# A change to a kernel

A Trainium2 kernel in raw Bass. Each change is traced through the code before it is run; then its result is given, and at the end why.

## The inputs

From the reference program:

~~~python
D_MODEL = 1024
BATCH = 1
SEQ = 512
DEPTH = 1
CONV_WIDTH = D_MODEL
CONV_K = 3
HEAD_DIM = 64
N_Q_HEADS = 8
N_KV_HEADS = 2
GQA_GROUP = N_Q_HEADS // N_KV_HEADS
WINDOW = 128
BLOCK = WINDOW
ROPE_THETA = 10000.0
Q_WIDTH = N_Q_HEADS * HEAD_DIM
KV_WIDTH = N_KV_HEADS * HEAD_DIM
D_FF = 2816
FFN_CONV_K = 3
EPS = 1e-5
IN_SIZES = (CONV_WIDTH, CONV_WIDTH, CONV_WIDTH, Q_WIDTH, KV_WIDTH, KV_WIDTH, D_MODEL, D_MODEL)
IN_WIDTH = sum(IN_SIZES)
IN_SPLITS = tuple(int(c) for c in np.cumsum(IN_SIZES)[:-1])
N_SB_HEADS = 8
N_FOX_HEADS = 8
SB_WIDTH = N_SB_HEADS * HEAD_DIM
FOX_WIDTH = N_FOX_HEADS * HEAD_DIM
MIX_WIDTH = SB_WIDTH + FOX_WIDTH
IN_WIDTH_2 = 3 * SB_WIDTH + 3 * FOX_WIDTH + N_FOX_HEADS
BLOCK_Q = 128
N_MOD = 9
EPS_2 = 1e-6
_drawn_inputs = setup_inputs
def setup_inputs(seed=0):
    out = dict(first_inputs(seed))
    for name, value in second_inputs(seed + 1).items():
        if name != "x":
            out[name + "_2"] = value
    return out
def setup_inputs(seed=0):
    import zlib
    import numpy as np
    out = dict(_drawn_inputs(seed))
    spreads = {}
    factors = {'b_attn_out': 4.341,
     'sinks': 5.548,
     'norm_ffn_w': 3.777,
     'ffn_conv_b': 5.4,
     'b_mod_2': 3.639,
     'g_ffn1_2': 6.342,
     'g_mix_2': 4.565,
     'g_q_2': 8.0,
     'g_k_2': 8.0,
     'g_ffn2_2': 7.942}
    for name, (base, spread) in spreads.items():
        noise = np.random.default_rng([zlib.crc32(name.encode()), seed]).standard_normal(out[name].shape)
        drawn = base * np.exp(spread * noise) if base else spread * noise
        out[name] = jnp.asarray(drawn.astype(out[name].dtype))
    for name, factor in factors.items():
        out[name] = (out[name] * factor).astype(out[name].dtype)
    return out
~~~

## The kernel

This version passes the check below. Parts that the changes do not touch are left out, as marked.

~~~python
from contextlib import ExitStack, contextmanager
import numpy as np
import concourse.bass as bass
from concourse import mybir
from concourse.alu_op_type import AluOpType as ALU
ACT = mybir.ActivationFunctionType
F32 = mybir.dt.float32
F32R = mybir.dt.float32r
I32 = mybir.dt.int32
AX_X = mybir.AxisListType.X
P = 128
SEQ = 512
TB = SEQ // P
D_MODEL = 1024
KC = D_MODEL // P
HEAD_DIM = 64
D_FF = 2816
FF_TILES = D_FF // P
FF_PARTS = (8, 8, 6)
assert sum(FF_PARTS) == FF_TILES
N_SWA_HEADS = 8
IN1 = dict(cb=0, cc=1024, cx=2048, q=3072, k=3584, v=3712, gc=3840, ga=4864)
IN2 = dict(sq=0, sk=512, sv=1024, fq=1536, fk=2048, fv=2560, ff=3072)
N_FOX = 8
N_MOD = 9
EPS1 = 1e-5
EPS2 = 1e-6
# ... lines 28 to 34 left out
CUT_SLOTS = 2
# ... lines 36 to 76 left out
    def now(self, signal, offset=0):
        return Point(signal, signal.total, signal.body + offset, self.loop)
    def wait(self, eng, *points):
        for p in points:
            if p is not None:
                self._queue(eng).append(("wait", p))
# ... lines 83 to 130 left out
VEC = {}
# ... lines 132 to 134 left out
        VEC[_name] = _r
# ... lines 136 to 155 left out
def two_blocks(nc, d, out):
    ctx = ExitStack()
    with ctx:
        def sb(name, shape, dt=F32, stack=ctx):
            return stack.enter_context(nc.sbuf_tensor(name, shape, dt))
# ... lines 161 to 166 left out
        w_hi = [sb(f"w_hi{n}", [P, KC, P], F32R) for n in range(CUT_SLOTS)]
        w_lo = [sb(f"w_lo{n}", [P, KC, P], F32R) for n in range(CUT_SLOTS)]
        x = sb("x", [P, KC, SEQ])
        vec = sb("vec", [P, 3 * P])
# ... lines 171 to 173 left out
        ones = sb("ones", [P, P])
# ... lines 175 to 180 left out
        sink_c = sb("sink_c", [P, N_SWA_HEADS])
        bf_c = sb("bf_c", [P, N_FOX])
        mod = sb("mod", [P, N_MOD * KC])
        gains = sb("gains", [P, 6 * KC])
# ... lines 185 to 187 left out
        t_a = [sb(f"t_a{n}", [P, SEQ + 2]) for n in range(2)]
# ... lines 189 to 196 left out
            y_lo = sb("y_lo", [P, KC, SEQ], F32R, r1)
            ctx.push(r1.pop_all())
        with ExitStack() as r2:
            x_in = sb("x_in", [P, TB, D_MODEL], F32, r2)
            vec_rows = sb("vec_rows", [P, 3, P], F32, r2)
        with ExitStack() as r2:
            mod_raw_v = [sb(f"mod_raw_v{n}", [P, KC, P], F32, r2) for n in range(2)]
            mod_raw = [sb(f"mod_raw{n}", [P, KC, P], F32, r2) for n in range(2)]
        with ExitStack() as r2:
            sq, sk = (sb(n, [P, KC // 2, SEQ], F32, r2) for n in ("sq", "sk"))
            nf_hi = sb("nf_hi", [N_FOX, SEQ], F32R, r2)
            nf_lo = sb("nf_lo", [N_FOX, SEQ], F32R, r2)
            f_hi = sb("f_hi", [P, 2, SEQ], F32R, r2)
            f_lo = sb("f_lo", [P, 2, SEQ], F32R, r2)
        with ExitStack() as r2:
            g_conv = sb("g_conv", [P, KC, SEQ], F32, r2)
# ... lines 213 to 219 stand in the diff
        with ExitStack() as r3:
            o_hi = sb("o_hi", [P, KC // 2, SEQ], F32R, r3)
            o_lo = sb("o_lo", [P, KC // 2, SEQ], F32R, r3)
        with ExitStack() as r3:
            q_hi = sb("q_hi", [P, 2, SEQ], F32R, r3)
            q_lo = sb("q_lo", [P, 2, SEQ], F32R, r3)
            v_hi = sb("v_hi", [P, TB, 2, P], F32R, r3)
            v_lo = sb("v_lo", [P, TB, 2, P], F32R, r3)
            k_hi = sb("k_hi", [P, SEQ], F32R, r3)
            k_lo = sb("k_lo", [P, SEQ], F32R, r3)
            att_a = sb("att_a", [P, TRI], F32, r3)
            att_b = sb("att_b", [P, TRI], F32, r3)
            p_hi = sb("p_hi", [P, TRI], F32R, r3)
            p_lo = sb("p_lo", [P, TRI], F32R, r3)
            ctx.push(r3.pop_all())
        ps = ctx.enter_context(nc.psum_tensor("ps", [P, 8, SEQ], F32))
# ... lines 236 to 243 left out
        unit_done = signal("unit_done")
        bank_free = [signal(f"bank_free{n}") for n in range(2)]
        x_landed, const_landed, vec_landed = signal("x_landed"), signal("const_landed"), signal("vec_landed")
        pos_landed, row_landed = signal("pos_landed"), signal("row_landed")
        mod_in = [signal(f"mod_in{n}") for n in range(2)]
        mod_in_v = [signal(f"mod_in_v{n}") for n in range(2)]
        mod_taken_v = [signal(f"mod_taken_v{n}") for n in range(2)]
        out_written = signal("out_written")
        pr = Program(signals, const_landed)
        do, wait, now = pr.do, pr.wait, pr.now
        S, A, V, G, T = "sync", "scalar", "vector", "gpsimd", "tensor"
        def a_fn(out_, in_, func, bias=0.0, scale=1.0, accum=None, sig=act):
            def fn(e, i):
                o, n, b, s, ac = (f(i) if callable(f) else f for f in (out_, in_, bias, scale, accum))
                kw = {"accum_out": ac} if ac is not None else {}
                return e.activation(o, n, func, bias=b, scale=s, **kw)
            return do(A, fn, sig)
        def v_tt(out_, a, b, op, sig=dve, eng=V):
            def fn(e, i):
                o, p_, q_ = (f(i) if callable(f) else f for f in (out_, a, b))
                return e.tensor_tensor(o, p_, q_, op)
            return do(eng, fn, sig)
        def v_ts(out_, a, s1, op0, s2=None, op1=None, sig=dve, eng=V):
            def fn(e, i):
                o, p_, c1, c2 = (f(i) if callable(f) else f for f in (out_, a, s1, s2))
                return e.tensor_scalar(o, p_, c1, c2, op0, op1) if op1 is not None else e.tensor_scalar(o, p_, c1, None, op0)
            return do(eng, fn, sig)
        def v_stt(out_, a, s, b, op0, op1, sig=dve):
            def fn(e, i):
                o, p_, c, q_ = (f(i) if callable(f) else f for f in (out_, a, s, b))
                return e.scalar_tensor_tensor(out=o, in0=p_, scalar=c, in1=q_, op0=op0, op1=op1)
            return do(V, fn, sig)
        def copy(eng, out_, in_, sig):
            def fn(e, i):
                o, n = (f(i) if callable(f) else f for f in (out_, in_))
                return e.activation(o, n, ACT.Copy) if eng == A else e.tensor_copy(o, n)
            return do(eng, fn, sig)
        def memset(eng, t, v, sig):
            return do(eng, lambda e, i: e.memset(t, v), sig)
        def dma(eng, dst, src, sig):
            def fn(e, i):
                return e.dma_start(dst(i) if callable(dst) else dst, src(i) if callable(src) else src)
            return do(eng, fn, sig, 16)
        def mm(out_, lhsT, rhs, start, stop=True, sig=None, skip=False):
            return do(T, lambda e, i: e.matmul(out_, lhsT, rhs, start=start, stop=stop, skip_group_check=skip), sig)
        def transpose(out_, in_, n, sig=None):
            return do(T, lambda e, i: e.transpose(out_, in_, consts[0:n, C_IDENT:C_IDENT + n]), sig)
        def three(out_, left, right, start, stop, sig=None, skip=False):
            mm(out_, left[0], right[0], start, skip, skip=skip and not start)
            mm(out_, left[0], right[1], False, skip, skip=skip)
            return mm(out_, left[1], right[0], False, stop or skip, sig, skip=skip)
        def vcol(name, k=0):
            return lambda i: col(vec, VEC[name] + (k(i) if callable(k) else k))
        def f32(t):
            return t.bitcast(F32)
        ring = {"u": 0, "lead": CUT_SLOTS}
        def strip(w, column, k0=0, n_k=KC):
            v = w.rearrange("(k p) n -> p k n", p=P)
            def at(i):
                c = column(i) if callable(column) else column
                return v[:, k0:k0 + n_k, c:c + P] if isinstance(c, int) else v[:, k0:k0 + n_k, bass.ds(c, P)]
            return at
        def cut(v):
            slot, c = v % RAW_SLOTS, v % CUT_SLOTS
            wait(A, now(raw_in[slot], 16))
            if v >= CUT_SLOTS:
                wait(A, now(unit_done))
# ... lines 311 to 317 stand in the diff
            if u >= RAW_SLOTS:
                wait(S, now(lo_cut, 1 - RAW_SLOTS - ring["lead"]))
            dma(S, w_raw[slot][:, 0:n_k, :], src, raw_in[slot])
            wait(T, now(lo_cut, 1 - ring["lead"]))
            if u >= 2:
# ... lines 323 to 344 stand in the diff
            else:
                ring["lead"] -= 1
            return b, last
        def rounds(n):
            @contextmanager
            def loop():
                u0 = ring["u"]
                with pr.rounds(n):
                    yield
                body = ring["u"] - u0
                assert body % RAW_SLOTS == 0
                ring["u"] += (n - 1) * body
            return loop()
        def bank(b):
            return ps[:, b, :]
        dma(S, consts[:, :], d["consts"], const_landed)
        x_tok = d["x"][0].rearrange("(t p) n -> p t n", p=P)
        for tb in range(TB):
            dma(S, x_in[:, tb, :], x_tok[:, tb, :], x_landed)
        for t, tile in enumerate(VEC_TILES):
            for name, n in tile:
                r = VEC[name] - t * P
                src = d[name]
                flat = src.rearrange(" ".join("abcd"[:len(src.shape)]) + " -> (" + " ".join("abcd"[:len(src.shape)]) + ")") \
                    if len(src.shape) > 1 else src
                dma(A, vec_rows[r:r + n, t, :], flat.rearrange("(r p) -> r p", p=P), vec_landed)
        pos32 = t_a[0][:, 2:2 + SEQ]
        dma(A, pos32.bitcast(I32), d["positions"].broadcast_to([P, SEQ]), pos_landed)
        dma(A, sink_c[:, :], d["sinks"].broadcast_to([P, N_SWA_HEADS]), row_landed)
        dma(A, bf_c[:, :], d["b_f_2"].broadcast_to([P, N_FOX]), row_landed)
        memset(G, ones[:, :], 1.0, pool)
        ones_set = memset(G, t_a[0][:, 0:2], 0.0, pool)
        memset(G, t_a[1][:, 0:2], 0.0, pool)
        for t in (q_hi, q_lo, v_hi, v_lo):
            zeros_set = memset(G, f32(t[:]), 0.0, pool)
        wait(V, now(const_landed))
        wait(V, ones_set)
        copy(V, ident_r[:, :], ident, dve)
        copy(V, mask_win[:, 0:P], consts[:, C_LE:C_LE + P], dve)
        copy(V, mask_win[:, P:2 * P], consts[:, C_GT:C_GT + P], dve)
        v_ts(mask_first[:, 0:P], ones[:, :], MASKED, ALU.mult)
        copy(V, mask_first[:, P:2 * P], consts[:, C_GT:C_GT + P], dve)
        copy(V, tri_neg[:, :], consts[:, C_TRIN:C_TRIN + P], dve)
        v_ts(ones_neg[:, :], ones[:, :], -1.0, ALU.mult)
        copy(V, ones_r[:, :], ones[:, :], dve)
        memset(V, ssum[:, :], 0.0, dve)
        consts_cut = now(dve)
        wait(T, now(const_landed))
        wait(T, now(x_landed))
        x_ready = []
        for c in range(KC):
            b = 2 + c % 4
            if c >= 4:
                wait(T, x_ready[c - 4])
            for tb in range(TB):
                t = transpose(ps[:, b, tb * P:(tb + 1) * P], x_in[:, tb, c * P:(c + 1) * P], P, pe if tb == TB - 1 else None)
            wait(A, t)
            x_ready.append(copy(A, x[:, c, :], bank(b), act))
        def add_square(c, s, x_done, first=False):
            wait(A, x_done)
            wait(A, now(dve))
            sq_done = a_fn(t_b[s][:, :], lambda i: one(x, c(i) if callable(c) else c), ACT.Square)
            wait(V, sq_done)
            wait(V, now(dve))
            if first:
                return copy(V, ssum[:, :], t_b[s][:, :], dve)
            return v_tt(ssum[:, :], ssum[:, :], t_b[s][:, :], ALU.add)
        ssum_cleared = now(dve)
        def sum_squares(chunk):
            squared, added = [], []
            for c in range(KC + 1):
                if c < KC:
# ... lines 417 to 419 left out
                    squared.append(a_fn(t_b[c % 2][:, :], x[:, c, :], ACT.Square))
                if c >= 1:
                    wait(V, squared[c - 1])
                    if c == 1:
                        wait(V, ssum_cleared)
                        added.append(copy(V, ssum[:, :], t_b[0][:, :], dve))
                    else:
                        wait(V, added[-1])
                        added.append(v_tt(ssum[:, :], ssum[:, :], t_b[(c - 1) % 2][:, :], ALU.add))
            return added[-1]
        wait(T, now(vec_landed))
        for t, rows in enumerate(VEC_ROWS):
            tr = transpose(ps[:, 6, t * P:t * P + rows], vec_rows[0:rows, t, :], rows, pe)
        wait(V, tr)
        for t, rows in enumerate(VEC_ROWS):
            vec_done = copy(V, vec[:, t * P:t * P + rows], ps[:, 6, t * P:t * P + rows], dve)
# ... lines 436 to 442 stand in the diff
            wait(A, now(dve))
            r = a_fn(rstd[:, :], bank(bank_), ACT.Ln, bias=eps_col(eps), scale=1.0 / n)
            wait(A, r)
            return a_fn(rstd[:, :], rstd[:, :], ACT.Exp, scale=-0.5)
        eps_at = {EPS1: 0, EPS2: 1}
        memset(G, small[:, 0:1], EPS1, pool)
        eps_set = memset(G, small[:, 1:2], EPS2, pool)
# ... lines 450 to 458 stand in the diff
            pending = []
            def low(c, hi):
                wait(V, hi)
                if shift is None:
                    ready[c] = v_tt(u_lo[:, c, :], t_b[c % 2][:, :], f32(u_hi[:, c, :]), ALU.subtract)
                else:
                    ready[c] = v_stt(u_lo[:, c, :], t_b[c % 2][:, :], shift(c), f32(u_hi[:, c, :]), ALU.add, ALU.subtract)
            wait(V, rstd_done)
            for c in range(KC):
                if len(pending) == 2:
                    low(*pending.pop(0))
                    wait(V, ready[c - 2])
                t = v_stt(t_b[c % 2][:, :], x[:, c, :], gain(c), rstd[:, :], ALU.mult, ALU.mult)
                wait(A, t)
                hi = a_fn(u_hi[:, c, :], t_b[c % 2][:, :], ACT.Identity, bias=shift(c) if shift else 0.0)
                pending.append((c, hi))
            for args in pending:
                low(*args)
            return ready
        for v in range(CUT_SLOTS):
            cut(v)
        ready = norm(lambda c: vcol("norm_mix_w", c), None, EPS1, ssum_done)
        u_act = (u_hi, u_lo)
        w1 = d["w_in"][0]
        def b_in(section, tile=0):
            base = IN1[section] // P
            return vcol("b_in", (lambda i: base + tile(i)) if callable(tile) else base + tile)
        ang, rnd, cos_t, sin_t = att_a[:, 0:SEQ], att_a[:, SEQ:2 * SEQ], att_b[:, 0:SEQ], att_b[:, SEQ:2 * SEQ]
        wait(V, now(pos_landed))
        p0 = copy(V, ang, pos32.bitcast(I32), dve)
        wait(V, p0)
        p0 = v_ts(ang, ang, consts[:, C_FREQ:C_FREQ + 1], ALU.mult)
        for table, turn, add in ((sin_t, 0.0, 0.0), (cos_t, 0.25, TWO_PI / 4)):
            wait(V, now(dve))
            v_ts(rnd, ang, 1.0 / TWO_PI, ALU.mult, turn, ALU.add)
            wait(V, now(dve))
            v_ts(rnd, rnd, ROUND, ALU.add)
            wait(V, now(dve))
            v_ts(rnd, rnd, ROUND, ALU.subtract)
            wait(V, now(dve))
            v_stt(table, rnd, -PI_A, ang, ALU.mult, ALU.add)
            wait(V, now(dve))
            v_stt(table, rnd, -PI_B, table, ALU.mult, ALU.add)
            wait(V, now(dve))
            if add:
                v_ts(table, table, add, ALU.add)
                wait(V, now(dve))
            t = v_ts(table, table, 3.141592, ALU.min, -3.141592, ALU.max)
            wait(A, t)
# ... lines 508 to 514 stand in the diff
            r = mm(bank(4 + c % 2), consts[:, C_ROT:C_ROT + P], dst, True, True, pe)
            wait(V, r)
            wait(V, tables_done)
            s = v_tt(t_b[0][:, :], bank(4 + c % 2), sin_t, ALU.mult)
            t = v_tt(t_b[1][:, :], dst, cos_t, ALU.mult)
            wait(V, t)
            r = v_tt(dst, t_b[0][:, :], t_b[1][:, :], ALU.add)
            wait(V, r)
            return r
        raws = []
        for c in range(5):
            b, done = unit(strip(w1, IN1["q"] + c * P), u_act, ready=ready if c == 0 else None)
            dst = q1[:, c, :] if c < 4 else k1[:, 0, :]
            wait(A, done)
# ... lines 529 to 540 stand in the diff
        wait(A, t)
        copy(A, k1[:, 0, :], bank(2), act)
        k_done = copy(A, k1[:, 1, :], bank(3), act)
        SCALE = HEAD_DIM ** -0.5
        def stage_q_k(q_src, k_src):
            for n in range(2):
                rows = slice(HEAD_DIM * n, HEAD_DIM * (n + 1))
                a_fn(q_hi[rows, n, :], lambda i, r=rows: q_src(i)[r, :], ACT.Copy, scale=SCALE)
                wait(V, now(act))
                v_stt(q_lo[rows, n, :], lambda i, r=rows: q_src(i)[r, :], SCALE, f32(q_hi[rows, n, :]), ALU.mult, ALU.subtract)
            kh = copy(A, k_hi[:, :], k_src, act)
            wait(V, kh)
            return v_tt(k_lo[:, :], k_src, f32(k_hi[:, :]), ALU.subtract)
        def stage_v(v_src):
            for n in range(2):
                cols = slice(HEAD_DIM * n, HEAD_DIM * (n + 1))
                vh = copy(A, v_hi[:, :, n, cols], lambda i, n=n: v_src(i, n), act)
                wait(V, vh)
                v_cut = v_tt(v_lo[:, :, n, cols], lambda i, n=n: v_src(i, n), f32(v_hi[:, :, n, cols]), ALU.subtract)
            return v_cut
        def stage(q_src, k_src, v_src, sources):
# ... lines 562 to 564 left out
            wait(A, zeros_set)
            return stage_q_k(q_src, k_src), stage_v(v_src)
        W_BANK = (2, 3)
        W_N = 2 * P
        O_BANK = AUX
        def win_scores(n, k_cut):
            wait(T, k_cut)
            for b in range(TB):
                reg = ps[:, W_BANK[b // 2], (b % 2) * W_N:(b % 2 + 1) * W_N]
                ks = slice(max(b - 1, 0) * P, (b + 1) * P)
                mm(reg, ident_r[:, :], (mask_win if b else mask_first)[:, :], True, False)
                own = reg if b else reg[:, P:W_N]
                bs = slice(b * P, (b + 1) * P)
                s = three(own, (q_hi[:, n, bs], q_lo[:, n, bs]), (k_hi[:, ks], k_lo[:, ks]), False, True,
                          pe if b == TB - 1 else None)
            return s
        def win_softmax(n, head, scores):
            mx, nm, den, es = small[:, 4:8], small[:, 8:12], small[:, 12:16], small[:, 16:20]
            sink = lambda i: col(sink_c, head(i))
            s4 = ps[:, W_BANK[0]:W_BANK[1] + 1, :].rearrange("p b (h n) -> p (b h) n", n=W_N)
# ... lines 585 to 587 left out
            m2 = v_ts(nm, mx, sink, ALU.max, -1.0, ALU.mult)
            wait(A, m2)
            for b in range(TB):
                reg = ps[:, W_BANK[b // 2], (b % 2) * W_N:(b % 2 + 1) * W_N]
                a_fn(att_a[:, b * W_N:(b + 1) * W_N], reg, ACT.Exp, bias=nm[:, b:b + 1], accum=den[:, b:b + 1])
            ex = a_fn(es, nm, ACT.Exp, bias=sink)
            wait(V, ex)
            v_tt(den, den, es, ALU.add)
# ... lines 596 to 598 left out
            for b in range(TB):
                w = att_a[:, b * W_N:(b + 1) * W_N]
                r = v_ts(w, w, den[:, b:b + 1], ALU.mult)
            return r
        def win_transpose(probs):
            wait(T, probs)
            for j in range(TB):
                for b in range(j, min(j + 2, TB)):
                    src = att_a[:, b * W_N + (0 if b > j else P):b * W_N + (P if b > j else W_N)]
                    at = (j % 2) * W_N + (b - j) * P
                    t = transpose(ps[:, 4 + j // 2, at:at + P], src, P, pe)
            return t
        def cut_from_banks(pieces, transposed):
            wait(A, transposed)
            cuts = []
            for b, at, n in pieces:
                h = copy(A, p_hi[:, at:at + n], ps[:, b, 0:n], act)
                wait(V, h)
                cuts.append(v_tt(p_lo[:, at:at + n], ps[:, b, 0:n], f32(p_hi[:, at:at + n]), ALU.subtract))
            return cuts
        def win_values(n, p_cut, v_cut):
            wait(T, p_cut[-1])
            wait(T, v_cut)
            for j in range(TB):
                w = min(2, TB - j) * P
                at = j * W_N
                o = three(ps[:, O_BANK, j * P:j * P + w], (v_hi[:, j, n, :], v_lo[:, j, n, :]),
                          (p_hi[:, at:at + w], p_lo[:, at:at + w]), n == 0 and j == 0, True,
                          pe if j == TB - 1 else None, skip=True)
            return o
        w_sources = (now(dve), now(act), now(bank_free[1]), now(bank_free[0]), k_done, v_done)
        TAP = KC
        def conv(dst, src, w_col, bias=None):
            v_ts(dst, src[:, 2:2 + SEQ], w_col(2), ALU.mult, *(() if bias is None else (bias, ALU.add)))
            wait(V, now(dve))
            v_stt(dst, src[:, 1:1 + SEQ], w_col(1), dst, ALU.mult, ALU.add)
            wait(V, now(dve))
            return v_stt(dst, src[:, 0:SEQ], w_col(0), dst, ALU.mult, ALU.add)
        with rounds(4):
            st, y_cuts = {}, [None, None]
            last_round = now(dve)
            for j in range(2):
                tile = lambda i, j=j: i * 2 + j
                for s, sec in enumerate(("cc", "cx", "cb", "gc")):
                    step = 4 * j + s
                    if step == 0:
                        st["k"], st["v"] = stage(
                            lambda i: one(q1, i), lambda i: one(k1, i // 2),
                            lambda i, n: v1[:, :, bass.ds((i // 2) * HEAD_DIM, HEAD_DIM)], w_sources)
                    if step == 1:
# ... lines 649 to 660 left out
                    if step == 5:
                        o = win_values(1, st["c"], st["v"])
                        wait(A, o)
                        copy(A, lambda i: one(q1, i), bank(O_BANK), act)
                    b, done = unit(strip(w1, lambda i, sec=sec, j=j: i * (2 * P) + (IN1[sec] + j * P)), u_act)
                    y = t_b[j]
                    if sec == "cc":
                        wait(A, done)
                        wait(A, last_round)
                        cc = a_fn(y[:, :], bank(b), ACT.Identity, bias=b_in("cc", tile), sig=bank_free[b])
                    elif sec == "cx":
                        wait(V, done)
                        wait(V, cc)
                        wait(V, now(dve))
                        cx = v_stt(t_a[j][:, 2:2 + SEQ], bank(b), b_in("cx", tile), y[:, :], ALU.add, ALU.mult, bank_free[b])
                        wait(V, cx)
                        cv = conv(y[:, :], t_a[j], lambda tap, t=tile: vcol("conv_mix_w", lambda i: tap * TAP + t(i)))
                    elif sec == "cb":
                        wait(V, done)
                        wait(V, cv)
                        yb = v_stt(y[:, :], bank(b), b_in("cb", tile), y[:, :], ALU.add, ALU.mult, bank_free[b])
# ... lines 682 to 685 left out
                    else:
                        wait(A, done)
# ... lines 688 to 698 left out
        with rounds(2):
            for c in range(4):
                tile = lambda i, c=c: i * 4 + c
                b, done = unit(strip(d["w_conv_out"][0], lambda i, c=c: i * (4 * P) + c * P), y_act,
                               ready=chunks_ready(y_cuts, KC) if c == 0 else None)
                wait(V, done)
                wait(V, g_done)
                g = lambda i, t=tile: one(g_conv, t(i))
                skipped = v_tt(g, g, bank(b), ALU.mult, bank_free[b])
        m_cuts = [None, None]
        with rounds(4):
            for j in range(2):
                tile = lambda i, j=j: i * 2 + j
                b, done = unit(strip(w1, lambda i, j=j: i * (2 * P) + (IN1["ga"] + j * P)), u_act)
                wait(A, done)
                wait(A, now(dve))
                ga = a_fn(t_b[j][:, :], bank(b), ACT.Sigmoid, bias=b_in("ga", tile), sig=bank_free[b])
                if j == 0:
                    wait(T, o_cut)
                b, done = unit(strip(d["w_attn_out"][0], lambda i, j=j: i * (2 * P) + j * P, n_k=KC // 2), (o_hi, o_lo), n_k=KC // 2)
                wait(V, done)
                wait(V, ga)
                wait(V, now(dve))
                t = v_stt(t_a[j][:, 2:2 + SEQ], bank(b), vcol("b_attn_out", tile), t_b[j][:, :], ALU.add, ALU.mult, bank_free[b])
                wait(V, t)
                wait(V, skipped)
                t = v_tt(t_b[j][:, :], t_a[j][:, 2:2 + SEQ], lambda i, t=tile: one(g_conv, t(i)), ALU.add)
                wait(A, t)
                h = copy(A, lambda i, t=tile: one(y_hi, t(i)), t_b[j][:, :], act)
                wait(V, h)
                m_cuts[j] = v_tt(lambda i, t=tile: one(y_lo, t(i)), t_b[j][:, :], lambda i, t=tile: f32(one(y_hi, t(i))), ALU.subtract)
        w_mod = d["w_mod_2"][0].rearrange("(k p) n -> p k n", p=P)
        wait(G, silu_c)
        wait(V, silu_c)
        wait(G, m_cuts[1])
        wait(G, now(unit_done))
        MOD_TILES = N_MOD * KC
        MOD_POOL = MOD_TILES - sum(FF_PARTS[:-1])
        for n in range(2):
            memset(G, mod_raw_v[n][:, 0, 0:1], 0.0, mod_taken_v[n])
        def mod_products(eng, sig, r, landed):
            wait(eng, landed)
            v_tt(r[:, :, :], r[:, :, :], c_act[:, :].unsqueeze(2).broadcast_to([P, KC, P]), ALU.mult, sig, eng)
        def mod_sums(eng, sig, r, dst):
            for h in (4, 2):
                wait(eng, now(sig))
                v_tt(r[:, 0:h, :], r[:, 0:h, :], r[:, h:2 * h, :], ALU.add, sig, eng)
            wait(eng, now(sig))
            return v_tt(dst, r[:, 0, :], r[:, 1, :], ALU.add, mod_taken_v[mod_raw_v.index(r)] if eng == V else sig, eng)
        def mod_strip(tile):
# ... lines 749 to 758 stand in the diff
                mod_products(G, pool, mod_raw[n], now(mod_in[n]))
                s = mod_sums(G, pool, mod_raw[n], lambda i, n=n: one(mod_acc, i * 2 + n if more else MOD_POOL - 2 + n))
                if more:
                    wait(G, s)
                    dma(G, mod_raw[n][:, :, :], mod_strip(lambda i, n=n: i * 2 + (n + 2)), mod_in[n])
        for n in range(2):
            dma(G, mod_raw[n][:, :, :], w_mod[:, :, n * P:(n + 1) * P], mod_in[n])
        with pr.rounds(MOD_POOL // 2 - 1):
            mod_tiles(True)
        mod_tiles(False)
        mod_summed = now(pool)
        def residual(w, acts, ready, gain=None, n_k=KC, k_row=0, squares=False, after=None):
            def four(tiles, static):
                for c, tile in enumerate(tiles):
                    b, done = unit(strip(w, lambda i, t=tile: t(i) * P, k_row, n_k), acts, n_k=n_k,
                                   ready=ready if tile is tiles[0] and (not static or tile(0) == 0) else None,
                                   ahead=not static or tile(0) < KC - 2)
                    if after and tile(0):
                        after(tile(0) - 1, r)
                    wait(V, done)
                    xt = lambda i, t=tile: one(x, t(i))
                    if gain is None:
                        r = v_tt(xt, xt, bank(b), ALU.add, bank_free[b])
                    else:
                        r = v_stt(xt, bank(b), lambda i, t=tile: gain(t(i)), xt, ALU.mult, ALU.add, bank_free[b])
# ... lines 784 to 797 left out
        sums = residual(d["w_mix_out"][0], y_act, chunks_ready(m_cuts, KC), squares=True)
        def ffn(ready, strips, hidden, w_down, gain, after=None, beside=None):
            t0 = 0
            for n, tiles in enumerate(FF_PARTS):
                h_cut = [None, None]
                with rounds(tiles // 2):
                    for j in range(2):
                        first = None
                        for s in range(2):
                            w, c0 = strips[s]
                            b, done = unit(strip(w, lambda i, j=j, c0=c0, t0=t0: i * (2 * P) + (c0 + (t0 + j) * P)), u_act,
                                           ready=ready if n == 0 and j == 0 and s == 0 else None)
                            first = hidden(s, b, done, j, lambda i, j=j, t0=t0: i * 2 + (t0 + j), first)
                            if beside and s == 0 and n < len(FF_PARTS) - 1:
                                beside(0, j, lambda i, j=j, t0=t0: i * 2 + (t0 + j))
                        wait(A, first)
                        h = copy(A, lambda i, j=j: one(y_hi, i * 2 + j), t_b[j][:, :], act)
                        wait(V, h)
                        h_cut[j] = v_tt(lambda i, j=j: one(y_lo, i * 2 + j), t_b[j][:, :],
                                        lambda i, j=j: f32(one(y_hi, i * 2 + j)), ALU.subtract)
                        if beside and n < len(FF_PARTS) - 1:
                            beside(1, j, lambda i, j=j, t0=t0: i * 2 + (t0 + j))
                last = n == len(FF_PARTS) - 1
                if last:
                    clear_ssum()
                r = residual(w_down, y_act, chunks_ready(h_cut, tiles), gain, tiles, t0,
                             squares=last and not after, after=after if last else None)
                t0 += tiles
            return r
        def conv_hidden(s, b, done, j, tile, before):
            if s == 0:
                wait(A, done)
                wait(A, now(dve))
                t = a_fn(t_a[j][:, 2:2 + SEQ], bank(b), ACT.Copy, sig=bank_free[b])
                wait(V, t)
                wait(V, now(act))
                cv = conv(t_b[j][:, :], t_a[j], lambda tap: vcol("ffn_conv_w", lambda i: tap * FF_TILES + tile(i)),
                          vcol("ffn_conv_b", tile))
                wait(A, cv)
                return a_fn(t_b[j][:, :], t_b[j][:, :], ACT.Silu)
            wait(V, done)
            wait(V, before)
            return v_tt(t_b[j][:, :], t_b[j][:, :], bank(b), ALU.mult, bank_free[b])
        def glu_hidden(s, b, done, j, tile, before):
            if s == 0:
                wait(A, done)
                wait(A, now(dve))
                return a_fn(t_b[j][:, :], bank(b), ACT.Silu, sig=bank_free[b])
            wait(V, done)
            wait(V, before)
            return v_tt(t_b[j][:, :], t_b[j][:, :], bank(b), ALU.mult, bank_free[b])
        ready = norm(lambda c: vcol("norm_ffn_w", c), None, EPS1, sums)
        up1 = d["w_ffn_up"][0]
        sums = ffn(ready, ((up1, 0), (up1, D_FF)), conv_hidden, d["w_ffn_down"][0], None, beside=mod_step)
        mod_v_summed = [now(s) for s in mod_taken_v]
        wait(T, sums)
# ... lines 854 to 876 stand in the diff
            return lambda c: gains[:, s * KC + c:s * KC + c + 1]
        def factor_of(s):
# ... lines 879 to 887 stand in the diff
            ev = {}
            for s, (name, n_k, k0) in enumerate((("q", KC, 0), ("k", KC, 0), ("v", KC // 2, 0), ("v", KC // 2, KC // 2))):
                if front:
                    front(s, ev)
                b, done = unit(strip(w2, lambda i, c0=IN2[cols + name]: i * P + c0, k0, n_k), u_act, n_k=n_k, k0=k0,
                               part=None if name != "v" else k0 // (KC // 2),
                               bank=ev["v_bank"] if k0 else None, ready=ready if s == 0 else None)
                if s == 0:
                    wait(A, done)
                    ev["q"] = copy(A, lambda i: one(q_dst, i), bank(b), bank_free[b])
                elif s == 1:
                    wait(V, done)
                    ev["k"] = copy(V, lambda i: one(k_dst, i), bank(b), bank_free[b])
                elif s == 2:
                    ev["v_bank"] = b
                else:
                    v_t = t_a[0][:, 2:2 + SEQ]
                    wait(A, done)
                    t = copy(A, v_t, bank(b), bank_free[1 - b])
                    if behind:
                        behind(ev)
                    wait(T, t)
                    for tb in range(TB):
                        t = transpose(ps[:, b, tb * P:(tb + 1) * P], v_t[:, tb * P:(tb + 1) * P], P, pe)
                    wait(A, t)
                    ev["v"] = copy(A, lambda i: one(v_dst, i), bank(b), bank_free[b])
            return ev
        b, done = unit(strip(w2, IN2["ff"] + N_FOX - P), u_act, ready=ready)
        wait(A, done)
        wait(A, now(dve))
        t = copy(A, t_b[0][:, :], bank(b), bank_free[b])
        wait(T, t)
        F_BANK, NF = 6, TB * N_FOX
        for tb in range(TB):
            f = transpose(ps[:, F_BANK, tb * P:(tb + 1) * P], t_b[0][:, tb * P:(tb + 1) * P], P, pe)
        fa, fe, fl = (att_a[:, n * NF:(n + 1) * NF] for n in range(3))
        wait(V, f)
        fs = v_tt(fa.rearrange("p (t n) -> p t n", n=N_FOX), bank(F_BANK).rearrange("p (t n) -> p t n", n=P)[:, :, P - N_FOX:P],
                  bf_c[:, :].unsqueeze(1).broadcast_to([P, TB, N_FOX]), ALU.add)
        do(A, lambda e, i: e.preload_act_table_set(LN_EXP))
        wait(A, fs)
        a_fn(fe, fa, ACT.Abs)
        wait(A, now(act))
        a_fn(fe, fe, ACT.Exp, scale=-1.0)
        wait(A, now(act))
        ln = a_fn(fe, fe, ACT.Ln, bias=1.0)
        wait(V, ln)
        lf = v_stt(fl, fa, 0.0, fe, ALU.min, ALU.subtract)
        with rounds(4):
            sb_ev = project("s", sq, sk, sv)
        wait(T, lf)
        for tb in range(TB):
# ... lines 940 to 945 left out
        wait(T, f_done)
        for tb in range(TB):
# ... lines 948 to 952 left out
        for t in (f_hi, f_lo):
            wait(G, mod_sum)
# ... lines 955 to 959 left out
        def tri_values(n, p_cut, v_cut, out_bank=O_BANK):
            wait(T, v_cut)
            for j in range(TB):
                wait(T, p_cut[TRI_BANK[j]])
# ... lines 964 to 970 left out
        def sb_scores(n, k_cut):
            wait(T, k_cut)
# ... lines 973 to 977 left out
        def sb_keep(n, scores):
# ... lines 979 to 989 left out
            wait(G, r)
# ... lines 991 to 1003 left out
        def sb_later(n, p_cut):
            for t in range(TB):
                wait(T, p_cut[TRI_BANK[t]])
# ... lines 1007 to 1020 left out
        wait(T, nf_done)
        def head_square(src, c, done):
            wait(A, done)
# ... lines 1024 to 1040 left out
        def sb_behind(ev):
# ... lines 1042 to 1044 left out
            wait(T, ev["q2"])
            wait(T, ev["k2"])
# ... lines 1047 to 1100 left out
        def fox_transpose(n, probs, buf):
            wait(T, probs)
# ... lines 1103 to 1107 left out
        def fox_stage(pair, scored):
            wait(A, scored)
            wait(G, scored)
# ... lines 1111 to 1115 left out
        def fox_pair(pair, more):
# ... lines 1117 to 1119 left out
            wait(T, *staged)
# ... lines 1121 to 1124 left out
            t0 = fox_transpose(0, fox_divide(0, e0, att_a), att_a)
# ... lines 1126 to 1136 left out
        wait(G, *fox_sources)
# ... lines 1138 to 1141 left out
        ready = {}
        for c in range(KC):
            src = (sq if c < KC // 2 else fq)[:, c % (KC // 2), :]
# ... lines 1145 to 1149 left out
        sums = residual(d["w_o_2"][0], u_act, ready, factor_of(1), squares=True)
        ready = norm(gain_of(2), shift_of(2), EPS2, sums)
        out_tok = out[0].rearrange("(t p) n -> p t n", p=P)
        def write_out(c, done):
            wait(T, done)
# ... lines 1155 to 1160 left out
            wait(G, r)
            dma(G, out_tok[:, :, c * P:(c + 1) * P], dst.rearrange("p (t n) -> p t n", n=P), out_written)
        ffn(ready, ((d["w2_gate_2"][0], 0), (d["w2_up_2"][0], 0)), glu_hidden, d["w2_down_2"][0], factor_of(2), after=write_out)
        wait(G, now(out_written))
# ... lines 1165 to 1184 left out
~~~

## The check

Each version is built for the chip and then run in the instruction-level simulator with its race detector on. The run must end, and the outputs must be finite and agree with the reference within bounds. A version can fail by a data race, a semaphore race, a deadlock, NaN or inf, wrong values, a read of memory that it has not written, or a refusal by the build. The simulator fills memory that was never written with NaN and refuses most reads of bytes that still belong to an earlier tile.

## Change 1, to the kernel above

~~~diff
--- before.py
+++ after.py
@@ -213,7 +213,6 @@
             q1 = sb("q1", [P, KC // 2, SEQ], F32, r2)
             k1 = sb("k1", [P, 2, SEQ], F32, r2)
             v1 = sb("v1", [P, TB, P], F32, r2)
-            bv_row = sb("bv_row", [P, P], F32, r2)
             ctx.push(r2.pop_all())
         with ExitStack() as r3:
             mod_acc = sb("mod_acc", [P, N_MOD * KC, P], F32, r3)
@@ -311,7 +310,7 @@
             copy(A, w_hi[c][:, :, :], w_raw[slot][:, :, :], hi_cut)
             wait(V, now(hi_cut))
             v_tt(w_lo[c][:, :, :], w_raw[slot][:, :, :], f32(w_hi[c][:, :, :]), ALU.subtract, lo_cut)
-        def unit(src, acts, n_k=KC, k0=0, tokens=False, ready=None, ahead=True, bank=None, part=None):
+        def unit(src, acts, n_k=KC, k0=0, ready=None, ahead=True, bank=None, part=None):
             u = ring["u"]
             slot, c = u % RAW_SLOTS, u % CUT_SLOTS
             b = u % 2 if bank is None else bank
@@ -323,22 +322,11 @@
                 wait(T, now(bank_free[u % 2]))
             ready = ready or {}
             last = None
-            if not tokens:
-                for k in range(n_k):
-                    wait(T, ready.get(k))
-                    last = three(ps[:, b, :], (w_hi[c][:, k, :], w_lo[c][:, k, :]),
-                                 (acts[0][:, k0 + k, :], acts[1][:, k0 + k, :]), k == 0 and part != 1,
-                                 k == n_k - 1 and part != 0, unit_done if k == n_k - 1 else None)
-            else:
-                for k in range(k0, k0 + n_k):
-                    wait(T, ready.get(k))
-                for tb in range(TB):
-                    cols = slice(tb * P, (tb + 1) * P)
-                    for k in range(n_k):
-                        end = tb == TB - 1 and k == n_k - 1
-                        last = three(ps[:, b, cols], (acts[0][:, k0 + k, cols], acts[1][:, k0 + k, cols]),
-                                     (w_hi[c][:, k, :], w_lo[c][:, k, :]), k == 0, k == n_k - 1,
-                                     unit_done if end else None)
+            for k in range(n_k):
+                wait(T, ready.get(k))
+                last = three(ps[:, b, :], (w_hi[c][:, k, :], w_lo[c][:, k, :]),
+                             (acts[0][:, k0 + k, :], acts[1][:, k0 + k, :]), k == 0 and part != 1,
+                             k == n_k - 1 and part != 0, unit_done if k == n_k - 1 else None)
             ring["u"] += 1
             if ahead:
                 cut(u + 2)
@@ -436,7 +424,6 @@
         ssum_done = sum_squares(lambda c: x_ready[c])
         wait(A, vec_done)
         silu_c = a_fn(c_act[:, :], vec[:, VEC["c_2"]:VEC["c_2"] + KC], ACT.Silu)
-        x_final = [now(act)] * KC
         def root(bank_, eps, sig_ready, n):
             do(A, lambda e, i: e.preload_act_table_set(LN_EXP))
             wait(A, sig_ready)
@@ -450,9 +437,10 @@
         wait(A, eps_set)
         def eps_col(eps):
             return small[:, eps_at[eps]:eps_at[eps] + 1]
-        def norm(gain, shift, eps, sums_done):
+        def norm(gain, shift, eps, sums_done, beside=lambda: None):
             wait(T, sums_done)
             total = mm(bank(AUX), ones[:, :], ssum[:, :], True, True, pe)
+            beside()
             rstd_done = root(AUX, eps, total, D_MODEL)
             wait(A, now(unit_done))
             ready = {}
@@ -508,7 +496,6 @@
             tables_done = a_fn(table, table, ACT.Sin)
         x_in_free = now(pe)
         wait(A, x_in_free)
-        bv_in = dma(A, bv_row[:, :], d["b_in"][:, IN1["v"]:IN1["v"] + P].broadcast_to([P, P]), row_landed)
         def rope(dst, raw_done, c):
             wait(T, raw_done)
             wait(T, now(dve))
@@ -529,12 +516,16 @@
             raws.append((dst, a_fn(dst, bank(b), ACT.Identity, bias=b_in("q", c), sig=bank_free[b])))
             if c:
                 rope(*raws[c - 1], c - 1)
-        b, done = unit(strip(w1, IN1["v"]), u_act, tokens=True)
+        b, done = unit(strip(w1, IN1["v"]), u_act)
         k_roped = rope(*raws[4], 4)
-        wait(V, done)
-        wait(V, bv_in)
-        v_done = v_tt(v1[:, :, :], bank(b).rearrange("p (t n) -> p t n", n=P),
-                      bv_row[:, :].unsqueeze(1).broadcast_to([P, TB, P]), ALU.add, bank_free[b])
+        v_t = t_a[0][:, 2:2 + SEQ]
+        wait(A, done)
+        t = a_fn(v_t, bank(b), ACT.Identity, bias=b_in("v", 0), sig=bank_free[b])
+        wait(T, t)
+        for tb in range(TB):
+            t = transpose(ps[:, 6, tb * P:(tb + 1) * P], v_t[:, tb * P:(tb + 1) * P], P, pe)
+        wait(A, t)
+        v_done = copy(A, v1[:, :, :], bank(6).rearrange("p (t n) -> p t n", n=P), act)
         wait(T, k_roped)
         for kv in range(2):
             t = mm(bank(2 + kv), consts[:, C_DUP + kv * P:C_DUP + (kv + 1) * P], k1[:, 0, :], True, True, pe)
@@ -749,10 +740,10 @@
             return lambda i: w_mod[:, :, bass.ds(tile(i) * P, P)]
         def mod_step(half, j, tile):
             if half == 0:
-                wait(S, now(mod_taken_v[j]))
-                dma(S, mod_raw_v[j][:, :, :], mod_strip(lambda i: tile(i) + MOD_POOL), mod_in_v[j])
+                wait(A, now(mod_taken_v[j]))
+                dma(A, mod_raw_v[j][:, :, :], mod_strip(lambda i: tile(i) + MOD_POOL), mod_in_v[j])
+            else:
                 mod_products(V, dve, mod_raw_v[j], now(mod_in_v[j]))
-            else:
                 mod_sums(V, dve, mod_raw_v[j], lambda i: one(mod_acc, tile(i) + MOD_POOL))
         def mod_tiles(more):
             for n in range(2):
@@ -854,23 +845,26 @@
         total = mm(bank(AUX), ones[:, :], ssum[:, :], True, True, pe)
         wait(T, mod_summed)
         wait(T, *mod_v_summed)
-        for t in range(MOD_TILES):
-            mod_sum = mm(ps[:, 6, t:t + 1], mod_acc[:, t, :], ones[:, 0:1], True, True, pe if t == MOD_TILES - 1 else None)
+        def mod_columns(t0, t1, bank_):
+            for t in range(t0, t1):
+                r = mm(ps[:, bank_, t:t + 1], mod_acc[:, t, :], ones[:, 0:1], True, True, pe if t == t1 - 1 else None)
+            return r
+        def mod_gains(t0, t1, bank_, summed, s_):
+            wait(V, summed)
+            m = v_tt(mod[:, t0:t1], ps[:, bank_, t0:t1], vec[:, VEC["b_mod_2"] + t0:VEC["b_mod_2"] + t1], ALU.add)
+            wait(V, m)
+            g = VEC[("g_ffn1_2", "g_mix_2", "g_ffn2_2")[s_]]
+            sc = mod[:, (3 * s_ + 1) * KC:(3 * s_ + 2) * KC]
+            v_stt(gains[:, s_ * KC:(s_ + 1) * KC], sc, 1.0, vec[:, g:g + KC], ALU.add, ALU.mult)
+            ga = mod[:, (3 * s_ + 2) * KC:(3 * s_ + 3) * KC]
+            return v_ts(gains[:, (3 + s_) * KC:(4 + s_) * KC], ga, 1.0, ALU.add, 0.5 if s_ != 1 else 1.0, ALU.mult)
+        M1, M2, M3 = 36, 48, 60
+        mod_sum1 = mod_columns(0, M1, 6)
         rstd_done = root(AUX, EPS1, total, D_MODEL)
         wait(V, rstd_done)
         wait(V, total)
         sums = sum_squares(lambda c: v_stt(x[:, c, :], x[:, c, :], vcol("norm_final_w", c), rstd[:, :], ALU.mult, ALU.mult))
-        wait(V, mod_sum)
-        m = v_tt(mod[:, :], ps[:, 6, 0:MOD_TILES], vec[:, VEC["b_mod_2"]:VEC["b_mod_2"] + MOD_TILES], ALU.add)
-        wait(V, m)
-        for s, g in enumerate(("g_ffn1_2", "g_mix_2", "g_ffn2_2")):
-            sc = mod[:, (3 * s + 1) * KC:(3 * s + 2) * KC]
-            v_stt(gains[:, s * KC:(s + 1) * KC], sc, 1.0, vec[:, VEC[g]:VEC[g] + KC], ALU.add, ALU.mult)
-            ga = mod[:, (3 * s + 2) * KC:(3 * s + 3) * KC]
-            gains_done = v_ts(gains[:, (3 + s) * KC:(4 + s) * KC], ga, 1.0, ALU.add, 0.5 if s != 1 else 1.0, ALU.mult)
-        for t in (q_hi, q_lo, v_hi, v_lo):
-            wait(G, mod_sum)
-            zeros_set = memset(G, f32(t[:]), 0.0, pool)
+        gains_done = mod_gains(0, M1, 6, mod_sum1, 0)
         def shift_of(s):
             return lambda c: mod[:, 3 * s * KC + c:3 * s * KC + c + 1]
         def gain_of(s):
@@ -879,9 +873,16 @@
             return lambda c: col(gains, (3 + s) * KC + c) if isinstance(c, int) else col(gains, c + (3 + s) * KC)
         wait(V, gains_done)
         wait(A, gains_done)
-        ready = norm(gain_of(0), shift_of(0), EPS2, sums)
+        ready = norm(gain_of(0), shift_of(0), EPS2, sums, lambda: mod_columns(M1, M2, 5))
+        mod_gains(M1, M2, 5, now(pe), 1)
         sums = ffn(ready, ((d["w1_gate_2"][0], 0), (d["w1_up_2"][0], 0)), glu_hidden, d["w1_down_2"][0], factor_of(0))
-        ready = norm(gain_of(1), shift_of(1), EPS2, sums)
+        mod_columns(M2, M3, 4)
+        ready = norm(gain_of(1), shift_of(1), EPS2, sums, lambda: mod_columns(M3, MOD_TILES, 4))
+        mod_sum = now(pe)
+        mod_gains(M2, MOD_TILES, 4, mod_sum, 2)
+        for t in (q_hi, q_lo, v_hi, v_lo):
+            wait(G, mod_sum)
+            zeros_set = memset(G, f32(t[:]), 0.0, pool)
         w2 = d["w_in_2"][0]
         wait(A, mod_sum)
         def project(cols, q_dst, k_dst, v_dst, ready=None, front=None, behind=None):
~~~

### Trace

1. Hunks in order.
 - `bv_row` (512 B per partition) is no longer allocated.
 - `unit` loses its `tokens` parameter and its token-major branch.
 - `x_final` goes.
 - `norm` gains `beside`, called between the AUX matmul and `root`.
 - The DMA `bv_in` into `bv_row` on `row_landed` goes.
 - v is now produced feature-major in bank b, biased by ScalarE into `t_a[0]`, transposed into bank 6 and copied by ScalarE to `v1`. `wait(V, done)` and `wait(V, bv_in)` go.
 - `mod_step` issues its DMA from A, and `mod_products` moves to half 1.
 - The 72 mod columns are split at 36, 48 and 60 over banks 6, 5, 4 and 4, and `mod`/`gains` are computed in three parts.
 - The zeroing memsets move after the third part.

2. `unit` without `tokens`. The kept branch is the old `not tokens` branch, and the only caller that passed `tokens=True` is the v unit. `unit_done` still rises once per unit. For v, `out = w.T @ acts` gives [128 v features, 512 tokens] in one bank. `unit` calls 0 to 4 make q and k, and this is u = 5, so b = 1. That closes.

3. v data path. `b_in("v", 0)` gives base 3712 // 128 = 29, a whole column of `vec`, and feature p is on partition p, so the bias is right. `v_t = t_a[0][:, 2:2 + SEQ]` earlier held the positions. Could A overwrite them before V reads them? V's `copy(V, ang, ...)` precedes the table operations, and A waits on `t` from those before `Sin`, so the read is over. The two zero pad columns are not touched.

4. Transposes. Four fp32 transposes fill bank 6, `tb*128` to `(tb+1)*128`, after `wait(T, t)`. Earlier use of bank 6 is the `vec_rows` transposes, read by V up to `vec_done`, on which A waited before `silu_c`. T's wait on the later A instruction therefore covers that read. The copy views the bank as [p, t, n], with token t*128+p on partition p and feature n, which is the `v1` layout. The next writer of `t_a[0]` is `cx` on V, after `wait(V, done)` for a later matmul. The Trainium skill states that matmuls complete in program order, so the transposes have read by then.

5. `bank_free[b]` is still raised once, now by A's bias instruction. `v_done` is an `act` point, listed in `w_sources`. Nothing is unmet there.

6. The removed waits. `row_landed` had three DMAs in the old version: `sink_c`, `bf_c`, and `bv_row`, each adding 16. `bv_in` is the point at total 48, so `wait(V, bv_in)` made V wait for all three, `sink_c` and `bf_c` included. Now the total is 32, and the diff puts no wait in its place. Who else waits on `row_landed`? In the printed lines the name occurs in its `signal` line and in the two `dma(A, ...)` lines, and nowhere in a `wait`.

7. First reader of `sink_c`: `m2 = v_ts(nm, mx, sink, ALU.max, -1.0, ALU.mult)` on V, then A's `a_fn(es, nm, ACT.Exp, bias=sink)` after `wait(A, m2)`. Could another wait carry the landing? `w_sources` has `dve`, `act`, the two `bank_free`, `k_done` and `v_done`; each is an engine increment. None of the engine chains behind them waited on `row_landed`. V waited on `const_landed` and `pos_landed`; T on `const_landed`, `x_landed` and `vec_landed`. `pos_landed` is a different semaphore, raised by an earlier DMA on the same A queue. The Trainium skill's DMA page says that completion is not FIFO per issuing engine, and that the ordering a kernel author has is the completion semaphore. So that does not cover `sink_c`.

8. Could the left-out lines wait? The three before `m2` (585 to 587) have to wait for `scores`, form `mx`, and order it before `m2`, which fills the room. The three in 562 to 564 belong to `stage`, whose `sources` argument is listed above. Lines 649 to 660 are not visible, and a wait there cannot be excluded. The old code had no need of one, as `bv_in` covered V and `m2` covered A.

9. `bf_c` has lost the same wait: `fs = v_tt(..., bf_c[:, :].unsqueeze(1)..., ALU.add)` on V stands right after `wait(V, f)`, an increment of T, with no wait on `row_landed`. It too had rested on the point 48.

10. `mod_step`. A waits on `mod_taken_v[j]`, loads `mod_raw_v[j]`; V waits on `mod_in_v[j]` at half 1, multiplies and sums. Does A wait for a V that waits for A? The first count of `mod_taken_v` is the memset's, and a later count is V's previous `mod_sums` for that j, whose load A had already issued. No cycle. V's products still wait for the load of the same trip.

11. Mod columns. Part 0 to 36 gives shift, scale and gain of stage 0 (0 to 24). Part 36 to 48 completes stage 1 (24 to 48); columns 32 to 35 of its scale were written by the first part. Parts 48 to 60 and 60 to 72 complete stage 2, both read together after `now(pe)`. Each column is a single start/stop matmul, so clearing bits harms nothing. Bank 5 is written inside `norm` after `sums`, and V reads it after T's last column. `mod_acc` now lives through the first second-block FFN, which uses among others `y_hi`, `y_lo`, `t_b`, `u` and banks 0 and 1. The memsets of `q_hi` and its companions, which share its space, wait on the last `mod_sum`.

12. Gains of stage 1 are read by V and the shift by A only in the second `norm`, after an FFN full of `dve` waits. That closes.

13. Weighing. The v path, the mod split and the load move come out ordered. What remains is the lost wait on `row_landed`: reads of `sink_c` on V and A, with nothing printed that orders them after their DMA write, and a read of `bf_c` on V that has lost the same wait. In time the loads land far earlier, so values would likely be right, but a race detector goes by ordering. The forecast is a data race, first met at `sink_c` in `win_softmax`; the uncertainty is a possible wait in an omitted line.

Verdict before the run: it fails with a data race (chance of passing: 22 in 100).

### Result

The version failed with a data race.

~~~text
RaceCondition: Single-core race (core 0)
READ(sink_c) without proper synchronization with prior op WRITE(sink_c) that updates row_landed to 16, but this READ only waited on row_landed >= 0. The prior op is SDMA packets on HWDGE queue of Activation (qActDynamicHW) engines 0,1,2,3,4,5,6,7,8,9,10,11,12,13,14,15 (#16 on engine 0).
Prior Instruction I-1283 : ACT DMACopy out=[dt.float32@sink_c_set:[[8, 128], [1, 8]]] in=[dt.float32@in_sinks_set:[[0, 128], [1, 8]]] queue=qActDynamicHW mode=Copy oob_is_err=True cce_op=AluOpType.bypass single_packet=False ant_dge_precooked=True  update:S[row_landed]+=16
Current Instruction I-3900 : DVE TensorScalarPtr out=[dt.float32@small_set+8:[[40, 128], [1, 4]]] in=[dt.float32@small_set+4:[[40, 128], [1, 4]], dt.float32@sink_c_set:R[DVE_tmp_3905][[8, 128], [1, 1]], -1] op0=AluOpType.max reverse0=False op1=AluOpType.mult reverse1=False apply_transpose=False is_tensor_scalar_addr=False is_scalar_tensor_tensor=False is_tensor_tensor_scan=False negate_second_output=False  update:S[dve_done]++1
~~~

## Trying a fix

Steps 6 and 7 found this: I-1283, the `sinks` DMA, takes `row_landed` to 16, and I-3900, `m2` on V, had waited for 0. Step 9 names the same slip at `bf_c`. A repair can make V wait for both DMAs, count 32, before either read; one wait before the rounds does so.

~~~diff
--- before.py
+++ after.py
@@ -519,4 +519,5 @@
         b, done = unit(strip(w1, IN1["v"]), u_act)
         k_roped = rope(*raws[4], 4)
+        wait(V, now(row_landed))
         v_t = t_a[0][:, 2:2 + SEQ]
         wait(A, done)
~~~

V waits for `row_landed` at 32 once, ahead of `m2` and `fs` in its program order; A reads `sink_c` only after `m2`, so it inherits the order. Both DMAs are issued on A long before and depend on nothing of V, so no cycle arises, and no space is added. The v path, the `mod_step` load and the split mod columns recount as ordered, with `mod_acc` free by `mod_sum`. The left-out lines keep some risk of a second fault. Chance of passing: 87 in 100.

The patched version passed the check.

The pass confirms that V's wait for the full 32 orders the reads of `sink_c`, and the check finds no second fault; the patched version was not run on a chip. It cures the fault, and being ahead of `fs` on V it covers `bf_c` too, which no run tested alone. Nothing of the change is given up. The wait stands earlier in V's program than its first need; by the printed code a wait just before `m2` would also serve, on each pass of the loop.

## Why change 1 failed

The Trainium skill's DMA page makes the full completion semaphore the sign that data has landed. A chain of engine increments carries that order where an engine in the chain has itself waited for the full count, as V's `m2` carries it to A; after the change no engine had. Before the change `wait(V, bv_in)`, at total 48, covered the two loads issued before `bv_row`'s as well. On a chip the order is equally missing: the load is issued long before the read, so stale bytes are unlikely in practice; not run.

The trace in hindsight. The forecast was right; steps 6 and 7 decided it. The result settles the doubt of step 8, "a wait there cannot be excluded": V had waited on none. Step 9's second reader, `bf_c`, had lost the same wait by the printed lines, though the message does not name it; in the patched version V's wait stands before that read too. Step 12's "only" is too narrow: V also reads the shift of stage 1, in `low`, and it reads the stage 1 columns of `factor_of(1)` in the later `residual` of `w_o_2`; these reads come no earlier than that `norm`, so its conclusion stands.

To carry over. When a change deletes a DMA and the wait on it, list every earlier DMA counted on that semaphore and find what else makes each reader of those buffers wait.
